# A change to a kernel

A Trainium2 kernel in raw Bass. Each change is traced through the code before it is run; then its result is given, and at the end why.

## The inputs

From the reference program:

~~~python
D_MODEL = 1024
BATCH = 1
SEQ = 1024
DEPTH = 2
DEC_BATCH = 8
DEC_SEQ = 8
PAST_LEN = 4096
PAGE_SIZE = 128
HEAD_DIM = 64
NSA_HEADS = 12
NSA_KV_HEADS = 2
NSA_GROUP = NSA_HEADS // NSA_KV_HEADS
NSA_WIDTH = NSA_HEADS * HEAD_DIM
NSA_KV_WIDTH = NSA_KV_HEADS * HEAD_DIM
CMP_BLOCK = 64
CMP_HIDDEN = 128
SLC_BLOCK = CMP_BLOCK
SLC_TOPN = 16
WINDOW = 512
Q_CHUNK = 64
FORCED_SCORE = 1e4
XATTN_HEADS = 4
XATTN_WIDTH = XATTN_HEADS * HEAD_DIM
N_MEM = 256
POOL_WINDOWS = (2, 4, 8, 16)
POOL_GROUPS = len(POOL_WINDOWS)
POOL_GROUP_DIM = 192
POOL_WIDTH = POOL_GROUPS * POOL_GROUP_DIM
POOL_STATE = max(POOL_WINDOWS) - 1
MIX_WIDTH = NSA_WIDTH + XATTN_WIDTH
NSA_IN_WIDTH = NSA_WIDTH + 6 * NSA_KV_WIDTH + 3 * NSA_HEADS + XATTN_WIDTH
POOL_IN_WIDTH = POOL_WIDTH + XATTN_WIDTH
D_FF = 2816
CONV_WIDTH = 3
REL_BUCKETS = 32
REL_MAX_DIST = 128
N_NSA_LAYERS = (DEPTH + 1) // 2
N_POOL_LAYERS = DEPTH // 2
EPS = 1e-6
NEG_INF = -1e30
kernel_name = 'nsa_pool_hybrid_decode_step'
~~~

The reference program's inputs, by name, type and shape:

~~~text
x_prompt: float32 [1, 1024, 1024]
x_sample: float32 [8, 8, 1024]
cache_nsa_kv: float32 [1, 320, 128, 4, 2, 64]
cache_nsa_win: float32 [1, 8, 512, 2, 2, 64]
cache_mem_kv: float32 [2, 8, 256, 2, 4, 64]
state_pool: float32 [1, 8, 15, 768]
state_ffn_conv: float32 [2, 8, 2, 5632]
page_table: int32 [8, 32]
mem_prompt: float32 [1, 256, 1024]
rel_bias: float32 [32, 12]
g_mix: float32 [2, 1024]
g_mem: float32 [2, 1024]
g_ffn: float32 [2, 1024]
w_in_nsa: float32 [1, 1024, 1828]
q_gain_nsa: float32 [1, 64]
k_gain_nsa: float32 [1, 64]
cmp_pos: float32 [1, 2, 64, 64]
cmp_w1: float32 [1, 2, 64, 64, 128]
cmp_b1: float32 [1, 2, 128]
cmp_w2: float32 [1, 2, 128, 64]
cmp_b2: float32 [1, 2, 64]
w_in_pool: float32 [1, 1024, 1024]
w_pool_grp: float32 [1, 4, 192, 192]
pool_scale: float32 [1, 768]
w_mem_kv: float32 [2, 1024, 512]
xq_gain: float32 [2, 64]
xk_gain: float32 [2, 64]
w_out: float32 [2, 1024, 1024]
w_up: float32 [2, 1024, 5632]
conv_w: float32 [2, 3, 5632]
conv_b: float32 [2, 5632]
w_down: float32 [2, 2816, 1024]
~~~

## The kernel

This version passes the check below. Parts that the changes do not touch are left out, as marked.

~~~python
from contextlib import ExitStack
import math
import numpy as np
import concourse.bass as bass
from concourse import mybir
F32 = mybir.dt.float32
F32R = mybir.dt.float32r
I32 = mybir.dt.int32
ALU = mybir.AluOpType
ACT = mybir.ActivationFunctionType
X = mybir.AxisListType.X
P = 128
D_MODEL = 1024
KC = D_MODEL // P
SEQ = 1024
# ... lines 16 to 24 left out
G, R = 2, 6
# ... lines 26 to 34 left out
XH = 4
NMEM = 256
DFF = 2816
FC = DFF // P
# ... lines 39 to 54 left out
KH = KC // 2
BLOCKS = 7
RING = 4
QUARTERS = 6
PAIRS = (3, 3, 3, 2)
SPACE = 3 * 2 * KC * P + 2 * KH * P + KH * P
ROWS_UP = KH * BLOCKS
EXT = 2 + TE + B * (2 + L)
Y_AT = -(-2 * EXT // 8) * 8
CHUNK = -(-TH // P)
UP_PLACE = (0, 1, 6, 3, 4, 2, 5)
DOWN_SLOTS = (8, 4, 5, 3, 2, 6, 7, 0, 1)
SUM_ORDER = (3, 4, 2, 6)
DOWN_ORDER = tuple(range(BLOCKS))
GATED_ORDER = (3, 2, 4, 6), (3, 4, 6, 2)
JOINT_PARTS = (0,)
Z_Q, Z_KS, Z_KW, Z_XQ, Z_KC, Z_VC, Z_VS, Z_VW, Z_GATE = 0, 6, 7, 8, 10, 11, 12, 13, 14
NZ = 15
NORMED = 10
WHOLE = NORMED + 2
def pairs(eng, n, body, between=None):
    if between:
        body(0, 0, 0)
        body(1, 0, 1)
        between()
    if n // 2:
        with eng.Fori(1 if between else 0, n // 2) as j:
            body(j * 2, j, 0)
            body(j * 2 + 1, j, 1)
    if n % 2:
        body(n - 1, n // 2, 0)
def rest_of_pairs(eng, n, body, done):
    if done == 0:
        pairs(eng, n, body)
    else:
        if done == 1:
            body(1, 0, 1)
        with eng.Fori(1, n // 2) as j:
            body(j * 2, j, 0)
            body(j * 2 + 1, j, 1)
        if n % 2:
            body(n - 1, n // 2, 0)
class Kernel:
    def __init__(self, nc, ctx, ins, outs):
        self.nc, self.ctx, self.ins, self.outs = nc, ctx, ins, outs
        self.made, self.at = 0, {}
        self.sems_of, self.sems = None, []
        self.cleared = []
    def sb(self, ctx, name, shape, dtype=F32):
        self.made += 1
# ... lines 105 to 110 stand in the diff
        for s in sems:
            self.nc.gpsimd.sem_clear(s)
        self.cleared = sems
    def sem(self, ctx, name):
        if self.sems_of is not ctx:
            self.sems_of, self.sems = ctx, []
            ctx.callback(self.retire, self.sems)
        self.made += 1
        self.sems.append(self.nc.alloc_semaphore(f"{name}_{self.made}"))
        return self.sems[-1]
def wait_apart(k, eng, sem, value):
    eng.wait_ge(sem, value)
    eng.sem_inc(k.passed, 1)
LOOKUP = 32
HELD = -(-T // (2 * (CB // 2) * G * 2))
def load_pages(k, sp, b, pages, dst, loaded):
    with sp.Fori(0, PAGES // LOOKUP) as i:
        _, found = k.nc.values_load_multi_w_load_instructions(
            k.cst["page_table"][0:1, bass.ds(b * PAGES + i * LOOKUP, LOOKUP)], engines=(mybir.EngineType.SP,),
            min_val=0, max_val=k.n_pages - 1, skip_runtime_bounds_check_because="VectorE clamped the table to the pages that exist")
        for x in range(LOOKUP):
            sp.dma_start(dst[:, bass.ds(i * LOOKUP + x, 1), :].rearrange("p a n -> p (a n)"), pages[found[x]]).then_inc(loaded, 16)
def load_some_pages(k, eng, kind, b, a, e, pages, dst, loaded):
    _, found = k.nc.values_load_multi_w_load_instructions(
        k.cst["page_table"][0:1, b * PAGES + a:b * PAGES + e], engines=(kind,), min_val=0, max_val=k.n_pages - 1,
        skip_runtime_bounds_check_because="VectorE clamped the table to the pages that exist")
    for x in range(a, e):
        eng.dma_start(dst[:, x, :], pages[found[x - a]]).then_inc(loaded, 16)
def bank_set(k, s):
    return k.ps[:, 3 * s:3 * s + 3, :].rearrange("p b n -> p (b n)")[:, 0:T]
def cut_set(k, s):
    return k.ps[:, CUTS * s:CUTS * s + CUTS, 0:CUT]
def in_cuts(ap):
    return ap.rearrange("p (b n) -> p b n", b=CUTS)
def with_banks(k, s, *aps):
    split = (CUTS - 1) * CUT
    full = [ap[:, 0:split].rearrange("p (b n) -> p b n", n=CUT) for ap in aps]
    return ((*full, cut_set(k, s)[:, 0:CUTS - 1, :]),
            (*(ap[:, split:TE] for ap in aps), cut_set(k, s)[:, CUTS - 1, 0:TE - split]))
def samples(ap):
    return ap[:, SEQ:TE].rearrange("p (b q) -> p b q", b=B)
def load_constants(k, octx, names):
    for n in names:
        k.cst[n] = k.sb(octx, n, CONSTANTS[n])
    with ExitStack() as ctx:
        loaded = k.sem(ctx, "constants_loaded")
        block = ctx.enter_context(k.nc.Block())
        @block.sync
        def _(sp):
            for n in names:
                sp.dma_start(k.cst[n][:], k.ins[n]).then_inc(loaded, 16)
            sp.wait_ge(loaded, 16 * len(names))
def bias_views(k, area):
    flat = area[:, :, :, :].rearrange("p a b n -> p (a b n)")
    used = [0]
    def take(shape):
        n = math.prod(shape)
        used[0] += n
        names = "abc"[:len(shape)]
        return flat[:, used[0] - n:used[0]].rearrange(f"p ({' '.join(names)}) -> p {' '.join(names)}", **dict(zip(names, shape)))
# ... lines 171 to 178 left out
    def __init__(self, k, ctx, x, out, gain, room, loaded=None):
# ... lines 180 to 201 left out
        for done, cols, src, after in ((self.tail_rooted, slice(SEQ, T), self.tail(), self.tail_summed),
                                       (self.rooted, slice(0, SEQ), self.body(), self.summed)):
# ... lines 204 to 260 left out
class Weights:
    def __init__(self, k, ctx, name, cols, over=None):
# ... lines 263 to 265 left out
        else:
            self.whole, self.high, self.low = (
                k.nc.alloc_sbuf_tensor_at(n, [P, 2, cols], kind, offset=k.at[over.name] + 8 * cols * i) for i, (n, kind) in enumerate(kinds))
# ... lines 269 to 318 left out
def project(k, name, w, w_src, n, terms, make_tokens, read, following=(), late_load=None, next_w=None, part_following=True, norm=None):
# ... lines 320 to 417 left out
def first_stage(k, ctx, w, x, x_loaded, parts, z, gain, clamped, rows_loaded):
# ... lines 419 to 424 left out
    def cut(t, at, shape):
        n = math.prod(shape)
        flat = t[:, :, :].rearrange("p a n -> p (a n)")[:, at:at + n]
        return flat.rearrange("p (a b) -> p a b", a=shape[0])
    def over(t, at, name, shape, kind):
        return nc.alloc_sbuf_tensor_at(name, [P, *shape], kind, offset=k.at[t.name] + 4 * at)
# ... lines 431 to 477 left out
    def keys_bank(layer, ch):
        return k.ps[:, 4 * layer + ch, 0:NMEM]
# ... lines 480 to 525 left out
    def _(pe):
# ... lines 527 to 537 left out
        def products(layer, i):
# ... lines 539 to 542 left out
            for ch in range(2):
                at = slice(ch * P, (ch + 1) * P)
                for n, (a, b) in enumerate(((wh, mh), (wh, ml), (wl, mh))):
                    pe.matmul(keys_bank(layer, ch), a[:, at], b, start=i == 0 and n == 0, stop=i == KC - 1 and n == 2)
# ... lines 547 to 691 left out
def front(k, z, zs, spare, comp_k, comp_v, w1, gates, rows_loaded):
# ... lines 693 to 702 left out
    with ExitStack() as ctx:
# ... lines 704 to 803 left out
        def _(pe):
# ... lines 805 to 820 left out
            def hidden_layer(b, between=()):
# ... lines 822 to 825 left out
                todo = list(between)
# ... lines 827 to 851 left out
            def own_move(x):
# ... lines 853 to 855 left out
                for lp in range(2):
                    src = z[:, Z_KC + kv, 0:SEQ].rearrange("p (n l) -> p l n", l=2)[:, lp, :]
                    last = pe.matmul(k.ps[lp * HD:(lp + 1) * HD, 7, :], c["ident"][:, g * HD:(g + 1) * HD], src, start=True, stop=True)
                last.then_inc(own_moved, 1)
            def turn_values(i):
                if i >= 2:
                    pe.wait_ge(values_copied, i - 1)
                for t in range(4):
                    at = (4 * (i % 2) + t) * P
                    last = pe.transpose(k.ps[:, 6 + i % 2, t * P:(t + 1) * P], z[:, Z_VS + i // 2, at:at + P], c["ident"][:, :])
# ... lines 866 to 870 left out
            for t in range(QT):
                last = pe.transpose(k.ps[:, 2 + 5 * (t // 4), (t % 4) * P:(t % 4 + 1) * P], z[:, Z_GATE, t * P:(t + 1) * P], c["ident"][:, :])
# ... lines 873 to 965 left out
                    at = PAGES // 2 + (m - 1) * 4
                    load_half(1, at, at + 4)
            act.wait_ge(head_summed, NORMED)
            act.activation(in_cuts(head_rstd), head_sums, ACT.Sqrt, bias=c["head_bias"][:, 0:1], scale=c["head_scale"][:, 0:1]).then_inc(head_rooted, 1)
            act.activation(z[:, Z_GATE, :], z[:, Z_GATE, :], ACT.Sigmoid).then_inc(gates_on, 1)
            act.wait_ge(head_inverted, 1)
            act.wait_ge(parts_cleared, 1)
            act.activation(rstd_parts[0:HN, 0, :], head_rstd, ACT.Copy).then_inc(head_rounded, 1)
            act.wait_ge(bias_ready, 1)
            for b in range(B):
                cols = QP if b < B - 1 else WIDE
                act.wait_ge(hidden, b + 1)
                if b >= 2:
                    act.wait_ge(mapped, b - 1)
                for kv in range(2):
                    last = act.activation(hid[:, b % 2, kv, 0:cols].rearrange("p (g a c) -> p a g c", g=G, c=2),
                                          hidden_bank(b, kv, cols).rearrange("p (a g c) -> p a g c", g=G, c=2), ACT.Gelu_apprx_tanh, bias=bias[:, kv:kv + 1])
                last.then_inc(active, 1)
                if b + 2 < B:
                    load_half(b + 2)
            act.wait_ge(summed, 1)
            act.activation(rms[:, :], key_sums, ACT.Sqrt, bias=c["norm_bias"][:, Z_KS:Z_KS + 1],
                           scale=c["norm_scale"][:, Z_KS:Z_KS + 1]).then_inc(rooted, 1)
def prompt_attention(k, z, gates, area, comp_k, comp_v, mix):
    nc, c = k.nc, k.cst
    WK = WINDOW + P
    CUTW = 3 * P
    NEAR = 2 * P
    SMALL = 4 * P
    RING = 3
    PERIODS = [(i, x) for i in range(R) for x in range(QT // 2)]
    NP = len(PERIODS)
    AHEAD = 3
    SB, TB = 4, 2
    units = [(i, t) for i, x in PERIODS for t in (x, QT - 1 - x)]
    UN = len(units)
    with ExitStack() as ctx:
        sel_small = k.sb(ctx, "logits_selected_small", [P, RING, G, SMALL])
        win_small = k.sb(ctx, "logits_window_small", [P, RING, G, SMALL])
        sel_large = k.sb(ctx, "logits_selected_large", [P, RING - 1, G, SEQ])
        win_large = k.sb(ctx, "logits_window_large", [P, RING - 1, G, WK])
        lc = k.sb(ctx, "logits_blocks", [P, 2 * RING, G, NCP])
        mx = k.sb(ctx, "maxima", [P, 2 * RING, G * 3, 3])
        nmx = k.sb(ctx, "negated_maxima", [P, 2 * RING, G * 3])
        sums = k.sb(ctx, "sums", [P, 2 * RING, G * 3])
        coef = k.sb(ctx, "coefficients", [P, 2 * RING, G * 3])
        pt = k.sb(ctx, "probs_turned", [P, 4, 512])
        flat_z = z[:, :, :].rearrange("p a n -> p (a n)")
        def thirds(zt):
            third = zt[:, Z_KC:Z_GATE, :].rearrange("p a n -> p (a n)")
# ... lines 1016 to 1028 stand in the diff
        scored = k.sem(ctx, "scored")
        taken = k.sem(ctx, "scores_taken")
        biased = k.sem(ctx, "biased")
        exped = k.sem(ctx, "exped")
        scaled = k.sem(ctx, "probs_scaled")
        turned = k.sem(ctx, "turned")
        copied = k.sem(ctx, "turned_copied")
        valued = k.sem(ctx, "valued")
        placed = k.sem(ctx, "outputs_placed")
        block = ctx.enter_context(nc.Block())
        def slot(u):
            return u // 2 % RING * 2 + u % 2
        def selected(u):
            s = u // 2 % RING
            if u % 2 == 0:
                return sel_small[:, s, :, :]
            return sel_large[:, s, :, :] if s < RING - 1 else third_sel
        def window(u):
            s = u // 2 % RING
            if u % 2 == 0:
                return win_small[:, s, :, :]
            return win_large[:, s, :, :] if s < RING - 1 else third_win
        def to_turn(u, what):
            s = u // 2 % RING
            if what == "c":
                return turn_lc[:, slot(u), :, :]
            if u % 2 == 0:
                return (turn_sel_small if what == "s" else turn_win_small)[:, s, :, :]
            if s < RING - 1:
                return (turn_sel_large if what == "s" else turn_win_large)[:, s, :, :]
            return turn_third_sel if what == "s" else turn_third_win
        def widths(u):
            w = (units[u][1] + 1) * P
            return w, w if u % 2 == 0 else WK
        def group_list(u):
            t = units[u][1]
            first = 0 if u % 2 == 0 else t - 4
            every = [("s", y * P, y) for y in range(t + 1)]
            every += [("w", (y - first) * P, y) for y in range(first, t + 1)]
            every += [("c", 0, 0)]
            return [(u, every[y:y + 2]) for y in range(0, len(every), 2)]
        groups, ends = [], []
        for u in range(UN):
            groups += group_list(u)
            ends.append(len(groups))
        NGR = len(groups)
        NB = -(-NGR // 2)
        def phase_list(x):
            wl, ws = (QT - x) * P, (x + 1) * P
            first = wl - WK
            recent = ("large", ("keys", Z_KW, first, first + CUTW), [("edge", "w", 0, 0, P, 0), ("far", "w", P, P, CUTW - P, 1)])
            nearest = ("large", ("both", wl - NEAR, wl), [("near", "s", 0, wl - NEAR, NEAR, 2), ("near", "w", NEAR, CUTW, NEAR, 2)])
            oldest = min(CUTW, wl - NEAR) if x == 3 else {0: 2, 1: 1, 2: 2}[x] * P
            old = ("large", ("blocks", oldest), [("blocks", "c", 0, 0, NCP, 0), ("far", "s", NCP, 0, oldest, 0)])
            middle = [("large", ("keys", Z_KS, oldest, wl - NEAR), [("far", "s", 0, oldest, wl - NEAR - oldest, 1)])] if oldest < wl - NEAR else []
            def causal(branch, at):
                n = min(ws, NEAR)
                return [("near", branch, at + ws - n, ws - n, n, 0)] + ([("far", branch, at, 0, ws - n, 1)] if ws > n else [])
# ... lines 1087 to 1127 left out
        def _(pe):
# ... lines 1129 to 1137 left out
                return (flat_z[d, behind_blocks:behind_blocks + 2 * T].rearrange("p (s n) -> p s n", s=2)[:, :, 0:NCP + at[0]],
                        2 * (NCP + at[0]))
            def score(p, f):
                i, x = PERIODS[p]
                at = base[p] + f
                if at >= SB // G:
                    pe.wait_ge(taken, G * (at - SB // G + 1))
                query, what, _ = lists[p][f]
                t = x if query == "small" else QT - 1 - x
                for g in range(G):
                    d = group_rows(g)
                    keys, n = moving(d, what)
                    out_at = bank(at, g)[:, 0:n]
                    if "both" in what[0]:
                        out_at = out_at.rearrange("p (s n) -> p s n", s=2)
                    last = pe.matmul(out_at, z[d, i, t * P:(t + 1) * P], keys, start=True, stop=True)
                if f == 0 and x == 3:
                    for g in range(G):
                        d = group_rows(g)
                        last = pe.matmul(bank(at, g)[:, CUTW:CUTW + NCP], z[d, i, x * P:(x + 1) * P], flat_z[d, Z_KS * T - NCP:Z_KS * T], start=True, stop=True)
                last.then_inc(scored, 1)
            def turn(a):
                if a >= NGR:
                    return
                u, group = groups[a]
                if a == 0 or groups[a - 1][0] != u:
                    pe.wait_ge(scaled, u + 1)
                if a >= TB:
                    pe.wait_ge(copied, a - TB + 1)
                for y, (what, col, _) in enumerate(group):
                    src, w = to_turn(u, what), NCP if what == "c" else P
                    for g in range(G):
                        at_col = (2 * y + g) * P
                        last = pe.transpose(turned_bank(a)[0:w, at_col:at_col + P].bitcast(F32R), src[:, g, col:col + w], ident_r[:, :])
                last.then_inc(turned, 1)
            def values(a):
                if a >= NGR:
                    return
                u, group = groups[a]
                pe.wait_ge(copied, a + 1)
                first = a == 0 or groups[a - 1][0] != u
                if first and u >= 2:
                    pe.wait_ge(placed, u - 1)
                for y, (what, _, tile) in enumerate(group):
                    for g in range(G):
                        d = group_rows(g)
                        w, v = {"s": (P, k.vals[:, 0, tile, d]), "w": (P, k.vals[:, 1, tile, d]), "c": (NCP, comp_v[0:NCP, B, d])}[what]
                        last = pe.matmul(out(u)[d, :], v, pt[0:w, a % 4, (2 * y + g) * P:(2 * y + g + 1) * P],
                                         start=first and y == 0, stop=what == "c")
                if group[-1][0] == "c":
                    last.then_inc(valued, 1)
            for p, f in [(0, f) for f in range(len(lists[0]))] + [(1, f) for f in range(AHEAD)]:
                score(p, f)
            for j in range(-1, NB):
                if j >= 0:
                    for p, f in places.get(2 * j, ()):
                        score(p, f)
                turn(2 * j + 2)
                turn(2 * j + 3)
                if j >= 0:
                    for p, f in places.get(2 * j + 1, ()):
                        score(p, f)
                    values(2 * j)
                    values(2 * j + 1)
# ... lines 1202 to 1208 stand in the diff
            def far(h, n):
                return k.near_bias[:, h, 0:1].broadcast_to([P, n])
            def take(dst, src, bias, u, which, x):
                return dve.tensor_tensor_reduce(dst, src, bias, 1.0, LOWEST, ALU.add, ALU.max, mx[:, slot(u), which, x:x + 1])
            def blocks(u, at, g, col):
                i, t = units[u]
                return take(lc[:, slot(u), g, :], bank(at, g)[:, col:col + NCP], k.block_bias[:, i + g * R, 16 - 2 * t:32 - 2 * t], u, g * 3 + 2, 0)
            def lower(u):
                s = slot(u)
                dve.drain()
                dve.tensor_reduce(nmx[:, s, :], mx[:, s, :, :], X, ALU.max)
                dve.drain()
                dve.tensor_scalar(nmx[:, s, :], nmx[:, s, :], -1.0, None, ALU.mult)
                dve.drain()
                dve.tensor_tensor(lc[:, s, :, :], lc[:, s, :, :], nmx[:, s, 2:6:3].rearrange("p (g o) -> p g o", o=1).broadcast_to([P, G, NCP]),
                                  ALU.add).then_inc(biased, 1)
            def phase(p, f):
                at = base[p] + f
                small, large = 2 * p, 2 * p + 1
                i, x = PERIODS[p]
                dve.wait_ge(scored, at + 1)
                if f == 0:
                    if p == 2:
                        dve.wait_ge(rows_stored, 16)
                    if x < 2:
                        dve.memset(mx[:, slot(small), :, 1], LOWEST)
                        dve.drain()
                    elif x == 3:
                        dve.memset(mx[:, slot(large), 0:6:3, 1], LOWEST)
                        dve.drain()
                query, _, takes = lists[p][f]
                u = small if query == "small" else large
                for g in range(G):
                    h = i + g * R
                    b = bank(at, g)
                    for bias, branch, col, dst_at, n, piece in takes:
                        if bias == "blocks":
                            last = blocks(u, at, g, col)
                        else:
                            dst = selected(u) if branch == "s" else window(u)
                            add = {"near": near(h)[:, NEAR - n:NEAR] if n <= NEAR else None, "far": far(h, n), "edge": k.edge_bias[:, h, :]}[bias]
                            last = take(dst[:, g, dst_at:dst_at + n], b[:, col:col + n], add, u, g * 3 + (branch == "w"), piece)
                    if f == 0 and x == 3:
                        last = blocks(small, at, g, CUTW)
                    last.then_inc(taken, 1)
                if f + 1 < len(lists[p]) and query == "small" and lists[p][f + 1][0] == "large":
                    lower(small)
                elif f == len(lists[p]) - 1:
                    lower(large)
            def weigh(u):
# ... lines 1259 to 1380 left out
def sample_attention(k, octx, zs, comp_k, comp_v, mix, past, spare, past_spare, first, following):
# ... lines 1382 to 1394 left out
    with ExitStack() as ctx:
# ... lines 1396 to 1400 left out
        def in_spare(rows, *shape):
            at, used[0] = used[0], used[0] + math.prod(shape)
            names = "abc"[:len(shape)]
            return spare[0:rows, at:used[0]].rearrange(f"p ({' '.join(names)}) -> p {' '.join(names)}", **dict(zip(names, shape)))
# ... lines 1405 to 1485 left out
        def _(pe):
            w.start_pe(pe)
            ident = c["ident"]
            for _ in range(20):
                pe.transpose(k.ps[:, 7, 0:P], ident[:, :], ident[:, :])
# ... lines 1491 to 1500 left out
            for b in range(B):
                for v in range(2):
                    last = pe.transpose(k.ps[0:L, 4 + b // 2, (b % 2 * 2 + v) * P:(b % 2 * 2 + v + 1) * P], zs[:, Z_VS + v, of_sample(b)], ident[:, :])
# ... lines 1504 to 1510 left out
            for b in range(B):
                last = pe.transpose(k.ps[0:NCS, 3 * (b // 4), (b % 4) * ROWS:(b % 4 + 1) * ROWS], lc[:, b, :], ident[0:ROWS, 0:ROWS])
# ... lines 1513 to 1531 left out
            def turn(b, n):
# ... lines 1533 to 1538 left out
                for x, (what, col, w, _) in enumerate(turn_groups[n]):
                    src = ls[b % 2] if what == "s" else lw[0:ROWS, b % 2, :]
                    last = pe.transpose(k.ps[0:w, 4 + at % 2, x * ROWS:(x + 1) * ROWS], src[:, col:col + w], ident[0:ROWS, 0:ROWS])
# ... lines 1542 to 1560 left out
            def turn_back(b):
# ... lines 1562 to 1564 left out
                pe.transpose(k.ps[:, 3, 0:ROWS], os_[:, :], ident[0:ROWS, 0:ROWS]).then_inc(back, 1)
# ... lines 1566 to 1639 left out
        def _(dve):
# ... lines 1641 to 1660 left out
            for ch, add in ((0, k.row_tail[:, P:P + L]), (1, k.row_window[:, WINDOW:WIN])):
                dve.tensor_tensor(newl[:, :, ch, :], scores[:, :, ch, :], add.rearrange("p (o q) -> p o q", o=1).broadcast_to([ROWS, B, L]), ALU.add)
# ... lines 1663 to 1724 left out
                dve.reciprocal(cf[:, b, :], sums[:, b, :])
                dve.drain()
                dve.tensor_tensor(cf[:, b, 0:1], cf[:, b, 0:1], co[:, b, 2:3], ALU.mult)
                dve.tensor_tensor(cf[:, b, 1:2], cf[:, b, 1:2], co[:, b, 1:2], ALU.mult)
                dve.drain()
                dve.wait_ge(valued, b + 1)
                dve.scalar_tensor_tensor(out=os_[:, :], in0=outputs(b, 1), scalar=cf[:, b, 1:2], in1=oc[:, b, :], op0=ALU.mult, op1=ALU.add)
                dve.drain()
                dve.scalar_tensor_tensor(out=os_[:, :], in0=outputs(b, 0), scalar=cf[:, b, 0:1], in1=os_[:, :], op0=ALU.mult,
                                         op1=ALU.add).then_inc(combined, 1)
            def place(b):
                dve.wait_ge(back, b + 1)
                for g in range(G):
                    rows = slice(g * HD, (g + 1) * HD)
                    last = dve.tensor_copy(mix[rows, 0:R, SEQ + b * L:SEQ + (b + 1) * L],
                                           k.ps[rows, 3, g * GR:(g + 1) * GR].rearrange("p (r q) -> p r q", r=R))
                last.then_inc(placed, 1)
            for u in range(NS):
                take(0, u)
            for b in range(B):
                def ahead(u):
                    if b + 1 < B:
                        take(b + 1, u)
                copy(dve, b, 0)
                ahead(0)
                ahead(1)
                if b:
                    combine(b - 1)
                ahead(2)
                for n in range(2, NG):
                    if n % 2 == 0:
                        copy(dve, b, n)
                    if n == 6 and b:
                        place(b - 1)
                    ahead(n + 1)
            combine(B - 1)
            place(B - 1)
    w.finish_stage(0, following)
    return w
def memory_attention(k, layer, xq, mix_out, past=None, ahead=0, reload=None):
    nc, c = k.nc, k.cst
    NB4 = 4
    STEPS = QT + B // NB4
    with ExitStack() as ctx:
        keys = k.sb(ctx, "sample_mem_keys", [P, B, 2, NMEM])
        vals = k.sb(ctx, "sample_mem_values", [P, B, 2, 2 * P])
        qd = k.sb(ctx, "mem_queries_diagonal", [P, 2, B, XH, L])
        pr = k.sb(ctx, "mem_probs", [P, 2, XH * NMEM])
        mx = k.sb(ctx, "mem_maxima", [P, 2, XH])
        sums = k.sb(ctx, "mem_sums", [P, 2, XH])
# ... lines 1775 to 1780 stand in the diff
        maxed = k.sem(ctx, "mem_maxed")
        exped = k.sem(ctx, "mem_exped")
        turned = k.sem(ctx, "mem_turned")
        first_copied = k.sem(ctx, "mem_first_half_copied")
        second_copied = k.sem(ctx, "mem_second_half_copied")
        valued = k.sem(ctx, "mem_valued")
        normed = k.sem(ctx, "mem_normed")
        back = k.sem(ctx, "mem_turned_back")
        stored = k.sem(ctx, "mem_mixed")
        reloaded = k.sem(ctx, "tokens_reloaded")
        block = ctx.enter_context(nc.Block())
        @block.sync
        def _(sp):
            sp.dma_start(keys[:], k.ins["cmem_k"][layer].rearrange("b p n -> p b n").rearrange("p b (c n) -> p b c n", c=2)).then_inc(loaded, 16)
            sp.dma_start(vals[:], k.ins["cmem_v"][layer].rearrange("b p n -> p b n").rearrange("p b (c n) -> p b c n", c=2)).then_inc(loaded, 16)
            for b in range(ahead):
                past.load(k, sp, b)
            if reload:
                sp.dma_start(reload[0][:], reload[1]).then_inc(reloaded, 16)
                sp.wait_ge(reloaded, 16)
        def score_view(n):
            return k.ps[:, 2 * (n % 2):2 * (n % 2) + 2, :].rearrange("p b n -> p (b n)")
        def head_at(y):
            return 2 * (y % 2) + y // 2
        def turns_before(n, x):
            return 2 * n + x if n <= QT else QT + n + x
        def halves_of(n):
            return 2 if n < QT else 1
        VALUES, BACK = 6, 7
        @block.tensor
        def _(pe):
            def score(n):
                if n >= STEPS:
                    return
                if n >= 2:
                    pe.wait_ge(exped, n - 1)
                sv = score_view(n)
                if n < QT:
                    for y in range(XH):
                        h = head_at(y)
                        rows = slice((h % 2) * HD, (h % 2 + 1) * HD)
                        last = pe.matmul(sv[:, y * NMEM:(y + 1) * NMEM], xq[rows, h // 2, n * P:(n + 1) * P],
                                         k.mem_k[rows, layer, h // 2, :], start=True, stop=True)
                else:
                    if n == QT:
                        pe.wait_ge(placed, 1)
                        pe.wait_ge(loaded, 32)
                    for x in range(NB4):
                        b = (n - QT) * NB4 + x
                        for ch in range(2):
                            last = pe.matmul(sv[32 * x:32 * x + 32, 0:NMEM], qd[:, ch, b, :, :].rearrange("p h q -> p (h q)"),
                                             keys[:, b, ch, :], start=ch == 0, stop=ch == 1)
                last.then_inc(scored, 1)
            def turn(n, x):
                if n >= STEPS or x >= halves_of(n):
                    return
                if x == 0:
                    pe.wait_ge(exped, n + 1)
                    if n >= 1:
                        pe.wait_ge(first_copied, n)
# ... lines 1841 to 1847 stand in the diff
                    return
                pe.wait_ge(first_copied if x == 0 else second_copied, n + 1)
                if x == 0 and n >= 1:
                    pe.wait_ge(normed, n)
                s = 2 * (n % 2) + x
                if n < QT:
                    for hh in range(2):
                        h = head_at(2 * x + hh)
                        for mt in range(2):
                            last = pe.matmul(k.ps[:, VALUES, h * HD:(h + 1) * HD], pt[:, s, (2 * hh + mt) * P:(2 * hh + mt + 1) * P],
                                             k.mem_v[:, layer, mt, h * HD:(h + 1) * HD], start=mt == 0, stop=mt == 1)
                else:
                    for xx in range(NB4):
                        b = (n - QT) * NB4 + xx
                        for mt in range(2):
                            last = pe.matmul(k.ps[32 * xx:32 * xx + 32, VALUES, 0:2 * P], pt[:, s, mt * P + 32 * xx:mt * P + 32 * xx + 32],
                                             vals[:, b, mt, :], start=mt == 0, stop=mt == 1)
                if x + 1 == halves_of(n):
                    last.then_inc(valued, 1)
            def turn_back(n):
                pe.wait_ge(normed, n + 1)
# ... lines 1869 to 1875 stand in the diff
            turn(0, 0)
            turn(0, 1)
            score(2)
            for n in range(STEPS):
                turn(n + 1, 0)
                values(n, 0)
                turn(n + 1, 1)
                if n >= 1:
                    turn_back(n - 1)
                values(n, 1)
                score(n + 3)
            turn_back(STEPS - 1)
        @block.vector
        def _(dve):
            def maximum(n):
                if n >= STEPS:
                    return
                dve.wait_ge(scored, n + 1)
                heads = XH if n < QT else 1
                if n >= 2:
                    dve.wait_ge(exped, n - 1)
                dve.tensor_reduce(mx[:, n % 2, 0:heads], score_view(n)[:, 0:heads * NMEM].rearrange("p (h n) -> p h n", h=heads), X, ALU.max)
                dve.drain()
                dve.tensor_scalar(mx[:, n % 2, 0:heads], mx[:, n % 2, 0:heads], -1.0, None, ALU.mult).then_inc(maxed, 1)
            def copy_first(n):
                if n >= STEPS:
                    return
                heads, w = (XH, 512) if n < QT else (1, 2 * P)
                dve.wait_ge(exped, n + 1)
                dve.reciprocal(rs[:, n % 4, 0:heads], sums[:, n % 2, 0:heads])
                dve.wait_ge(turned, turns_before(n, 0) + 1)
                if n >= 2:
                    dve.wait_ge(valued, n - 1)
                dve.tensor_copy(pt[:, 2 * (n % 2), 0:w], k.ps[:, 4, 0:w]).then_inc(first_copied, 1)
            def norm(n):
                dve.wait_ge(valued, n + 1)
                if n >= 2:
                    dve.wait_ge(back, n - 1)
                dve.drain()
                if n < QT:
                    dve.tensor_tensor(o[:, n % 2, :].rearrange("p (a b d) -> p a b d", a=2, b=2), k.ps[:, VALUES, 0:2 * P].rearrange("p (a b d) -> p a b d", a=2, b=2),
                                      rs[:, n % 4, :].rearrange("p (b a o) -> p a b o", a=2, o=1).broadcast_to([P, 2, 2, HD]), ALU.mult).then_inc(normed, 1)
                else:
                    dve.tensor_scalar(o[:, n % 2, :], k.ps[:, VALUES, 0:2 * P], rs[:, n % 4, 0:1], None, ALU.mult).then_inc(normed, 1)
            maximum(0)
            maximum(1)
            dve.memset(qd[:], 0.0)
            dve.drain()
            for h in range(XH):
                rows = slice((h % 2) * HD, (h % 2 + 1) * HD)
                dve.tensor_copy(qd[rows, h // 2, :, h, :], samples(xq[rows, h // 2, :]))
            dve.drain().then_inc(placed, 1)
            copy_first(0)
            maximum(2)
            for n in range(STEPS):
                copy_first(n + 1)
                norm(n)
                maximum(n + 3)
        @block.scalar
        def _(act):
            def place(n):
                act.wait_ge(back, n + 1)
                if n < QT:
                    last = act.activation(mix_out[:, :, n * P:(n + 1) * P], k.ps[:, BACK, 0:2 * P].rearrange("p (c n) -> p c n", c=2), ACT.Copy)
                else:
                    for h in range(XH):
                        rows = slice((h % 2) * HD, (h % 2 + 1) * HD)
                        src = k.ps[rows, BACK, (h // 2) * P:(h // 2 + 1) * P].rearrange("p (b h q) -> p b h q", b=NB4, h=XH)[:, :, h, :]
                        b0 = (n - QT) * NB4
                        last = act.activation(samples(mix_out[rows, h // 2, :])[:, b0:b0 + NB4, :], src, ACT.Copy)
                last.then_inc(stored, 1)
            def exponentials(n):
                if n >= STEPS:
                    return
                heads = XH if n < QT else 1
                act.wait_ge(maxed, n + 1)
                if n >= 2:
                    act.wait_ge(turned, turns_before(n - 1, 0))
                    act.wait_ge(first_copied, n - 1)
                for h in range(heads):
                    last = act.activation(pr[:, n % 2, h * NMEM:(h + 1) * NMEM], score_view(n)[:, h * NMEM:(h + 1) * NMEM],
                                          ACT.Exp, bias=mx[:, n % 2, h:h + 1], accum_out=sums[:, n % 2, h:h + 1])
                last.then_inc(exped, 1)
            def copy_second(n):
                if n >= QT:
                    return
                act.wait_ge(turned, turns_before(n, 1) + 1)
                if n >= 2:
                    act.wait_ge(valued, n - 1)
                act.activation(pt[:, 2 * (n % 2) + 1, :], k.ps[:, 5, :], ACT.Copy).then_inc(second_copied, 1)
            exponentials(0)
            exponentials(1)
            copy_second(0)
            for n in range(STEPS):
                exponentials(n + 2)
                copy_second(n + 1)
                if n >= 1:
                    place(n - 1)
            place(STEPS - 1)
def pooled_input(k, w, w_src, x, x_saved, mix, xn, following):
# ... lines 1976 to 1985 left out
    with ExitStack() as ctx:
# ... lines 1987 to 1995 left out
        at = [0]
# ... lines 1997 to 2034 left out
        def windows(ch):
            return (POOLW[ch],) if ch < groups else POOLW[2 * (ch - groups):2 * (ch - groups) + 2]
# ... lines 2037 to 2079 left out
        def _(pe):
# ... lines 2081 to 2085 left out
            def group(n):
# ... lines 2087 to 2095 left out
                for y, ch in enumerate(of):
                    ph, pl = parts_of(order.index(ch))
# ... lines 2098 to 2138 left out
        def _(dve):
# ... lines 2140 to 2158 left out
            def sums(n):
                ch = order[n]
                widths = windows(ch)
# ... lines 2162 to 2174 left out
                dve.tensor_tensor(cp[:, PST:PST + 16], cp[:, PST:PST + 16], c["pool_counts"][:, ch, :], ALU.mult)
                dve.drain()
                share = c["pool_share"][:, ch:ch + 1]
# ... lines 2178 to 2220 left out
        def _(act):
# ... lines 2222 to 2238 left out
            for n, ch in enumerate(order):
# ... lines 2240 to 2242 left out
                act.activation(es[:, :, 0:PST], state[:, ch, :].rearrange("p (b n) -> p b n", b=B), ACT.Copy).then_inc(state_placed, 1)
                act.wait_ge(placed, n + 1)
                act.wait_ge(state_placed, n + 1)
                act.activation(tails[:, ch, 0:PST], ep[:, SEQ:EP], ACT.Copy)
                act.activation(tails[:, ch, PST:].rearrange("p (b n) -> p b n", b=B), es[:, :, L:ES], ACT.Copy).then_inc(tailed, 1)
# ... lines 2248 to 2266 left out
class FeedForwardSpace:
    def __init__(self, k, ctx, layer, space, x):
        self.k, self.layer, self.x = k, layer, x
        self.gain = k.cst["g_ffn"][:, layer, :]
        at = k.nc.sbuf_base
        def place(name, shape, kind=F32, offset=None):
            nonlocal at
            t = k.nc.alloc_sbuf_tensor_at(f"{name}_{layer}", [P, *shape], kind, offset=at if offset is None else offset)
            if offset is None:
                at += -(-4 * math.prod(shape) // 32) * 32
# ... lines 2277 to 2283 left out
        at = max(at, self.arena_at + 4 * 2 * max(PAIRS) * TE)
# ... lines 2285 to 2290 left out
        self.ring_high = place("weight_blocks_high", [RING, KH * P], F32R, offset=space_at + 2 * 4 * KC * P)
        self.ring_low = place("weight_blocks_low", [RING, KH * P], F32R, offset=space_at + 4 * 4 * KC * P)
        self.total = place("weight_sum", [KH * P], offset=space_at + 7 * 4 * KC * P)
        self.more_quarters = place("weight_quarters_more", [2, KH * P], offset=k.at[space.name] + 6 * 4 * KC * P)
        self.raw = place("tokens_unsplit", [ROWS_UP, TH], offset=self.tl_at)
# ... lines 2296 to 2298 left out
        self.sum_of_squares = place("sum_of_squares", [2, TH], offset=sums_at)[:, :, :]
# ... lines 2300 to 2347 left out
def feed_forward(k, layer, f, w, x, space, following=(), next_w=None, result=None, saved=None):
# ... lines 2349 to 2355 left out
    with ExitStack() as ctx:
        def over(name, at, shape, kind=F32):
            return nc.alloc_sbuf_tensor_at(f"{name}_{layer}", [P, *shape], kind, offset=at)
# ... lines 2359 to 2377 left out
        made = k.sem(ctx, "token_sums_made")
# ... lines 2379 to 2698 left out
        def _(act):
# ... lines 2700 to 2716 left out
            def round_sum(j):
                act.wait_ge(made, SUM_ORDER.index(j) + 1)
# ... lines 2719 to 2739 left out
            def edges(q, av):
                ch = q + av * FC
                products = ext[:, av, 2 + SEQ:2 + TE].rearrange("p (b q) -> p b q", b=B)
                es = ext[:, av, 2 + TE:EXT].rearrange("p (b n) -> p b n", b=B)
                act.activation(es[:, :, 0:2], conv_state[:, ch, :].rearrange("p (b n) -> p b n", b=B), ACT.Copy)
                act.activation(es[:, :, 2:2 + L], products, ACT.Copy)
                act.activation(tails[:, ch, 0:2], ext[:, av, SEQ:SEQ + 2], ACT.Copy)
                act.activation(tails[:, ch, 2:].rearrange("p (b n) -> p b n", b=B), products[:, :, L - 2:L], ACT.Copy)
            def tap(q, av):
                ch = q + av * FC
# ... lines 2750 to 2756 left out
                else:
                    act.wait_ge(made, 4)
                    act.wait_ge(up_split, 1)
                edges(q, av)
                act.activation(y[:, av, :], ext[:, av, 2:2 + TE], ACT.Identity, bias=conv_b[:, ch:ch + 1],
                               scale=conv_w[:, 2, ch:ch + 1]).then_inc(tapped, 1)
# ... lines 2763 to 2846 left out
        def _(dve):
# ... lines 2848 to 2854 left out
            for h in range(2):
                dve.tensor_tensor(spread[:, h, 0:full].rearrange("p (a n) -> p a n", n=P),
                                  c["ident"][:, :].rearrange("p (o n) -> p o n", o=1).broadcast_to([P, CHUNK - 1, P]),
                                  root[:, h, 0:CHUNK - 1].rearrange("p (a o) -> p a o", o=1).broadcast_to([P, CHUNK - 1, P]), ALU.mult)
                dve.tensor_scalar(spread[:, h, full:TH], c["ident"][:, 0:TH - full], root[:, h, CHUNK - 1:CHUNK], None, ALU.mult).then_inc(inverted, 1)
# ... lines 2860 to 2901 left out
            difference(x1, x2, x1, made)
            dve.tensor_tensor(x2, x4, x2, ALU.subtract).then_inc(made, 1)
            wait_product(dve, 0, 5)
            difference(t2_raw, x4, x1, made)
            difference(x3, x3, t2_raw, made)
# ... lines 2907 to 3030 left out
CONSTANTS = dict(
    page_table=[1, B * PAGES],
    ident=[P, P], ones=[P, P], halves=[P, P], edge_mask=[P, P], block_mask=[P, 32],
# ... lines 3034 to 3053 left out
        k.ps = ctx.enter_context(nc.psum_tensor("banks", [P, 8, 512], F32))
# ... lines 3055 to 3135 left out
    at = np.concatenate([g * PG + np.arange(P) for g in groups] + [g * PG + np.arange(P, PG) for g in groups])
    return at, np.array(POOLW)[at // PG]
def shape_constants():
    f = np.float32
    eye = np.eye(P, dtype=f)
    out = dict(ident=eye, ones=np.ones((P, P), f), halves=np.kron(np.eye(2), np.ones((HD, HD))).astype(f))
# ... lines 3142 to 3182 left out
def lay_out(a):
# ... lines 3184 to 3186 left out
    def chunks(w, cols=None, m=P, kchunks=None):
        kk = w.shape[0] // P
        return con(w.reshape(kk, P, -1, m).transpose(2, 1, 0, 3).reshape(-1, P, kk * m))
    def feature(g):
        return con(g.reshape(g.shape[0], -1, P).transpose(2, 0, 1))
# ... lines 3192 to 3242 left out
    n = cache.shape[0]
# ... lines 3244 to 3257 left out
def kernel(**inputs):
# ... lines 3259 to 3263 left out
    ins = {n: nc.dram_tensor(f"in_{n}", v.shape, mybir.dt.from_np(v.dtype), kind="ExternalInput").ap() for n, v in arrays.items()}
    outs = {n: nc.dram_tensor(f"out_{n}", s, F32, kind="ExternalOutput").ap() for n, s in _OUTS.items()}
    decoder(nc, ins, outs, a["cache_nsa_kv"].shape[1])
# ... lines 3267 to 3270 left out
    at = {s: c - Z_KS for s, c in enumerate((Z_KC, Z_VC, Z_KS, Z_VS, Z_KW, Z_VW))}
# ... lines 3272 to 3286 left out
~~~

## The check

Each version is built for the chip and then run in the instruction-level simulator with its race detector on. The run must end, and the outputs must be finite and agree with the reference within bounds. A version can fail by a data race, a semaphore race, a deadlock, NaN or inf, wrong values, a read of memory that it has not written, or a refusal by the build. The simulator fills memory that was never written with NaN and refuses most reads of bytes that still belong to an earlier tile.

## Change 1, to the kernel above

~~~diff
--- before.py
+++ after.py
@@ -105,6 +105,9 @@
         t = ctx.enter_context(self.nc.sbuf_tensor(f"{name}_{self.made}", shape, dtype))
         self.at[t.name] = self.nc.sbuf_base - 4 * math.prod(shape[1:])
         return t
+    def moved_by_bits(self, name, t):
+        self.made += 1
+        return self.nc.alloc_sbuf_tensor_at(f"{name}_to_turn_{self.made}", list(t.shape), F32R, offset=self.at[t.name])
     def retire(self, sems):
         for s in self.cleared:
             self.nc.release_semaphore(s)
@@ -1016,13 +1019,11 @@
             return (third[:, 0:G * SEQ].rearrange("p (g n) -> p g n", g=G),
                     third[:, G * SEQ:G * (SEQ + WK)].rearrange("p (g n) -> p g n", g=G))
         third_sel, third_win = thirds(z)
-        def moved_by_bits(name, t):
-            return nc.alloc_sbuf_tensor_at(name + "_to_turn", list(t.shape), F32R, offset=k.at[t.name])
         turn_sel_small, turn_win_small, turn_sel_large, turn_win_large, turn_lc = (
-            moved_by_bits(name, t) for name, t in (("selected_small", sel_small), ("window_small", win_small), ("selected_large", sel_large),
+            k.moved_by_bits(name, t) for name, t in (("selected_small", sel_small), ("window_small", win_small), ("selected_large", sel_large),
                                                    ("window_large", win_large), ("blocks", lc)))
-        turn_third_sel, turn_third_win = thirds(moved_by_bits("z", z))
-        ident_r = k.sb(ctx, "ident_rounded", [P, P], F32R)
+        turn_third_sel, turn_third_win = thirds(k.moved_by_bits("z", z))
+        ident_r = k.moved_by_bits("ident", c["ident"])
         rows_stored = k.sem(ctx, "rows_stored")
         stored = k.sem(ctx, "windows_stored")
         tails_loaded = k.sem(ctx, "bias_tails_loaded")
@@ -1202,7 +1203,6 @@
         @block.vector
         def _(dve):
             dve.memset(mx[:], LOWEST)
-            dve.tensor_copy(ident_r[:, :], c["ident"][:, :])
             dve.drain()
             def near(h):
                 return k.near_bias[:, h, :]
@@ -1775,6 +1775,7 @@
         rs = k.sb(ctx, "mem_rsums", [P, 4, XH])
         pt = k.sb(ctx, "mem_probs_turned", [P, 4, 512])
         o = k.sb(ctx, "mem_out", [P, 2, 2 * P])
+        turn_pr, turn_o, ident_r = (k.moved_by_bits(name, t) for name, t in (("mem_probs", pr), ("mem_out", o), ("ident", c["ident"])))
         loaded = k.sem(ctx, "mem_rows_loaded")
         placed = k.sem(ctx, "mem_queries_placed")
         scored = k.sem(ctx, "mem_scored")
@@ -1841,7 +1842,7 @@
                 elif n >= 1:
                     pe.wait_ge(second_copied, n)
                 for y in range(4 if n < QT else 2):
-                    last = pe.transpose(k.ps[:, 4 + x, y * P:(y + 1) * P], pr[:, n % 2, (4 * x + y) * P:(4 * x + y + 1) * P], c["ident"][:, :])
+                    last = pe.transpose(k.ps[:, 4 + x, y * P:(y + 1) * P].bitcast(F32R), turn_pr[:, n % 2, (4 * x + y) * P:(4 * x + y + 1) * P], ident_r[:, :])
                 last.then_inc(turned, 1)
             def values(n, x):
                 if x >= halves_of(n):
@@ -1869,7 +1870,7 @@
                 if n >= 1:
                     pe.wait_ge(stored, n)
                 for ch in range(2):
-                    last = pe.transpose(k.ps[:, BACK, ch * P:(ch + 1) * P], o[:, n % 2, ch * P:(ch + 1) * P], c["ident"][:, :])
+                    last = pe.transpose(k.ps[:, BACK, ch * P:(ch + 1) * P].bitcast(F32R), turn_o[:, n % 2, ch * P:(ch + 1) * P], ident_r[:, :])
                 last.then_inc(back, 1)
             score(0)
             score(1)
~~~

### Trace

1. The hunks in order.
 - `Kernel` gains `moved_by_bits`: it bumps `self.made` and calls `alloc_sbuf_tensor_at` with dtype F32R at `self.at[t.name]`.
 - `prompt_attention`: the local helper goes, and the seven users call the method. `ident_r` changes from a `k.sb` tile of [P, P] F32R to a view over `c["ident"]`.
 - Its vector block loses `dve.tensor_copy(ident_r[:, :], c["ident"][:, :])`. The memset of `mx` and the drain stay.
 - `memory_attention`: three new views, `turn_pr`, `turn_o` and `ident_r`.
 - Its `turn`: banks 4 and 5, `.bitcast(F32R)` output, `turn_pr` input, `ident_r` identity.
 - Its `turn_back`: bank 7, the same three substitutions with `turn_o`.
 - No semaphore, wait or increment line is altered.

2. Do the views land on the right bytes? `sb` records `self.at[t.name] = self.nc.sbuf_base - 4 * math.prod(shape[1:])`, so the start is right if the tile's size needs no padding at its end. `ident` is [P, P]: 512 bytes per partition. `pr` is [P, 2, 1024], since `XH * NMEM` is 4 × 256: 8192 bytes. `o` is [P, 2, 256]: 2048 bytes. All are multiples of 32, and F32R is 4 bytes wide, so index for index the views match.

3. Does each tile have an entry in `at`? `pr` and `o` are made by `k.sb`, and so is `c["ident"]`, with `ident=[P, P]` in `CONSTANTS`. The prompt tiles are also from `k.sb`, and `z` was looked up in the same way under `k.at[t.name]` before. The lookup is the same dictionary, now called `self.at`.

4. Could two views take one name? `memory_attention` has a `layer` argument and `ident` is now viewed in several places. The name is `f"{name}_to_turn_{self.made}"` and `self.made` rises on each call, so two calls never share a suffix. The generator in `memory_attention` is unpacked into three targets from three pairs, and the one in `prompt_attention` into five from five.

5. Who writes `ident_r` now? Under the new name, nothing. Its bytes are written under `ident` by a DMA in `first_stage`, and `sp.wait_ge(late_loaded, 16 * len(late))` holds that block until all have landed. The old `memory_attention` lines read `c["ident"][:, :]` at the same places, so the tile is live there. In `prompt_attention`, the removed copy itself read `c["ident"]`. The content is `np.eye(P)`: zeros and ones.

6. Does the removed copy take an order away? No wait belonged to it. It was the second vector instruction, followed by `dve.drain()`. The first PE reader of `ident_r` is `turn(0)`, behind `pe.wait_ge(scaled, u + 1)`. With the copy gone, PE reads a constant that no vector instruction here writes. The drain still separates `memset(mx)` from the first `take`.

7. Is the allocation disturbed? `prompt_attention` loses 512 bytes per partition, and `memory_attention` allocates views over existing tiles only after all its printed `k.sb` calls. Space cannot grow by this.

8. Are the new transposes legal? The Trainium skill's PSUM page says that transposes write the input dtype uncast, so the output's dtype has to be the input's. Input `turn_pr` is F32R, `ident_r` F32R, output `k.ps[...]` bitcast from F32 to F32R: same width, one 128-column slice each. `prompt_attention` has exactly this form in `turned_bank(a)[0:w, at_col:at_col + P].bitcast(F32R), src[:, g, col:col + w], ident_r[:, :]`. In bank 4 the four slices fill 4 × 128 × 4 = 2048 bytes, one bank; bank 7 uses 1024 bytes.

9. Would the build want F32R operands written by a rounding instruction? The old code copied `ident` into an F32R tile, which raises the question, and now `pr` is written as F32 by `act.activation(pr[:, n % 2, ...], ACT.Exp, ...)` and `o` as F32 by `dve.tensor_tensor`. In the prompt, `take` writes `selected(u)` in F32, but whether `weigh` rewrites those bytes through `to_turn` is left out. The Trainium skill does not say that such a rule exists for transposes. This stays a residual risk of refusal, without a printed line to support a failure.

10. Are the values kept? A transpose is out = in.T against an identity of exact ones; the uncast write in step 8 supports bit movement. Should the engine round instead, the softmax numbers in `pr` and the outputs in `o` would lose low bits; no page gives F32R's mantissa. The prompt already passes its probabilities this way, though `o` is a result and not a probability.

11. Order of the memory reads, at first, middle and last trips. QT = 8, since `SEQ` is 1024 and tiles are 128, and `STEPS` = 8 + 8/4 = 10.
 - `turn(0, 0)` waits `exped >= 1`, incremented by the last Exp of n = 0.
 - `turn(5, 0)` waits `exped >= 6` and `first_copied >= 5`, so bank 4 was emptied. `turn(5, 1)` waits `second_copied >= 5`.
 - `turn(9, 0)` waits `exped >= 10`; y runs 0 and 1, columns 0 to 255 of `pr[:, 1]`, which the single head wrote. Nothing unwritten is read.
 - Rewriting `pr[:, 0]` at n = 2 waits `turned >= turns_before(1, 0)` = 2, so both transposes of n = 0 have completed.

12. `o` likewise: `turn_back(n)` waits `normed >= n + 1` and, for n ≥ 1, `stored >= n`. `norm(n)` for n ≥ 2 waits `back >= n - 1`, which is the transpose of n − 2 in the same half. At n = 9: `back >= 8`, meeting n = 7's increment, the last user of half 1. The views cover the same bytes, so these waits also order accesses by address.

13. Do later readers see the bits correctly? `copy_first` and `copy_second` read `k.ps[:, 4, ...]` and `k.ps[:, 5, :]` as F32, and `place` reads bank 7 as F32. The `values` matmuls into bank 6 open with `start=mt == 0`, so no accumulation relies on what a transpose left in the bits of banks 4, 5 or 7.

14. Weighing. The riskiest new access is the F32R read of `pr` and `o` written as F32, with the identity under a name nothing writes. Bytes and order are closed by the `self.at` line, `pe.wait_ge(exped, n + 1)` and `pe.wait_ge(normed, n + 1)`; the form of the instruction is that of the prompt's `turn`. What remains is a possible producer check (refusal) and, behind it, rounding. No printed line leads to either, so a pass is forecast.

Verdict before the run: it passes the check (chance of passing: 80 in 100).

### Result

The version read memory that it had not written, or went out of bounds.

~~~text
RuntimeError: Attempt to read data for sbuf tensor ident_to_turn_144_3976 (id: 82) accessed memory that's potentially conflicting with
  - ident_5 (line 105, 
~~~

## Trying a fix

The message, cut after `ident_5 (line 105,`, says that a read under `ident_to_turn_144_3976` touches bytes of `ident_5`. The name comes from `moved_by_bits`; the 144 is its `self.made` suffix. `first_stage` writes those bytes only as `c["ident"]`, the tile made in `sb`. `ident_r = k.moved_by_bits("ident", c["ident"])` and the removed `tensor_copy` leave the view without a writer of its own. The same slip stands in `memory_attention` for `ident_r`; `turn_pr` and `turn_o` are read there too, while Exp writes `pr` and `norm` writes `o`. A repair has to let one tile be both written and read as F32R. F32R tiles for `pr` and `o`, and a copied identity in both stages, do that without renaming the constant that later F32 transposes still read.

~~~diff
--- before.py
+++ after.py
@@ -1024,5 +1024,5 @@
                                                    ("window_large", win_large), ("blocks", lc)))
         turn_third_sel, turn_third_win = thirds(k.moved_by_bits("z", z))
-        ident_r = k.moved_by_bits("ident", c["ident"])
+        ident_r = k.sb(ctx, "ident_rounded", [P, P], F32R)
         rows_stored = k.sem(ctx, "rows_stored")
         stored = k.sem(ctx, "windows_stored")
@@ -1204,4 +1204,5 @@
         def _(dve):
             dve.memset(mx[:], LOWEST)
+            dve.tensor_copy(ident_r[:, :], c["ident"][:, :])
             dve.drain()
             def near(h):
@@ -1770,11 +1771,11 @@
         vals = k.sb(ctx, "sample_mem_values", [P, B, 2, 2 * P])
         qd = k.sb(ctx, "mem_queries_diagonal", [P, 2, B, XH, L])
-        pr = k.sb(ctx, "mem_probs", [P, 2, XH * NMEM])
+        pr = k.sb(ctx, "mem_probs", [P, 2, XH * NMEM], F32R)
         mx = k.sb(ctx, "mem_maxima", [P, 2, XH])
         sums = k.sb(ctx, "mem_sums", [P, 2, XH])
         rs = k.sb(ctx, "mem_rsums", [P, 4, XH])
         pt = k.sb(ctx, "mem_probs_turned", [P, 4, 512])
-        o = k.sb(ctx, "mem_out", [P, 2, 2 * P])
-        turn_pr, turn_o, ident_r = (k.moved_by_bits(name, t) for name, t in (("mem_probs", pr), ("mem_out", o), ("ident", c["ident"])))
+        o = k.sb(ctx, "mem_out", [P, 2, 2 * P], F32R)
+        ident_r = k.sb(ctx, "mem_ident_rounded", [P, P], F32R)
         loaded = k.sem(ctx, "mem_rows_loaded")
         placed = k.sem(ctx, "mem_queries_placed")
@@ -1843,5 +1844,5 @@
                     pe.wait_ge(second_copied, n)
                 for y in range(4 if n < QT else 2):
-                    last = pe.transpose(k.ps[:, 4 + x, y * P:(y + 1) * P].bitcast(F32R), turn_pr[:, n % 2, (4 * x + y) * P:(4 * x + y + 1) * P], ident_r[:, :])
+                    last = pe.transpose(k.ps[:, 4 + x, y * P:(y + 1) * P].bitcast(F32R), pr[:, n % 2, (4 * x + y) * P:(4 * x + y + 1) * P], ident_r[:, :])
                 last.then_inc(turned, 1)
             def values(n, x):
@@ -1871,5 +1872,5 @@
                     pe.wait_ge(stored, n)
                 for ch in range(2):
-                    last = pe.transpose(k.ps[:, BACK, ch * P:(ch + 1) * P].bitcast(F32R), turn_o[:, n % 2, ch * P:(ch + 1) * P], ident_r[:, :])
+                    last = pe.transpose(k.ps[:, BACK, ch * P:(ch + 1) * P].bitcast(F32R), o[:, n % 2, ch * P:(ch + 1) * P], ident_r[:, :])
                 last.then_inc(back, 1)
             score(0)
@@ -1919,4 +1920,5 @@
                 else:
                     dve.tensor_scalar(o[:, n % 2, :], k.ps[:, VALUES, 0:2 * P], rs[:, n % 4, 0:1], None, ALU.mult).then_inc(normed, 1)
+            dve.tensor_copy(ident_r[:, :], c["ident"][:, :])
             maximum(0)
             maximum(1)
~~~

Every F32R operand of the new transposes is now written under the name that is read. The new identity copy precedes the drain in `maximum(0)`, whose last instruction raises `maxed`; `exped` carries that order to `turn(0, 0)`. Two risks remain: `memory_attention` needs 512 more bytes per partition, with its space total not printed, and F32R writes may round probabilities and outputs beyond the bounds. Both are judged less likely than a pass. Chance of passing: 62 in 100.

The patched version passed the check.

The run confirms that F32R tiles and a copied identity in both stages pass the check, the patched version not having been run on a chip. It removes the refused read and gives up the shared identity, at 512 bytes per partition in each stage. For the identity it only quiets the check: PE reads the same zeros and ones, from a copy. "A repair has to let one tile be both written and read as F32R" is too wide for `pr` and `o`: no run shows their views refused.

## Why change 1 failed

The rule that decides is the checker's, given in the statement of the check: most reads of bytes that still belong to an earlier tile are refused. Before the change, `dve.tensor_copy(ident_r[:, :], c["ident"][:, :])` protected the prompt's transposes, because it wrote a separate tile under the name that PE reads; `memory_attention` read `c["ident"]` itself.

A second tensor over a tile's bytes need not be refused as such: the passing kernel already reads views made by its local helper. Whether `weigh` writes them under their own names is in left-out lines. `ident_r` of change 1 is written by nothing under its own name. Whether the views of `pr` and `o`, written only under the old names, would be refused too is not shown.

On a chip the fault looks harmless (not run): the DMAs are awaited in full, which the Trainium skill's DMA page takes as landed, and the bytes are exact zeros and ones. Only the checker objects.

The trace in hindsight. Step 5 went wrong. It asked who writes `ident_r` and answered "Under the new name, nothing", which was the fault, then closed on the bytes having landed under `ident` and the tile being live. Arrival and lifetime do not decide whose bytes they are. The statement of the check was never applied to this view. Step 1 also miscounted: the local helper had six users, and the seventh call of the method is the new identity view.

The passing kernel's copy into a separate tile was a sign; step 6 treated its removal only as a question of order.

Step 14 named the identity among the riskiest accesses but closed it with `pe.wait_ge(exped, n + 1)` and `pe.wait_ge(normed, n + 1)`, which order `pr` and `o`, and with the `self.at` line, which gives only an address. The message is not the refusal of an F32 producer that step 9 raised, and the patched version does not test that risk, since it writes `pr`, `o` and both identity copies as F32R. It does bear on step 10: writing `pr` and `o` as F32R stayed within the bounds.

To carry over. When a change replaces a copied tile by a second tensor laid over an existing one, check under which name the bytes are written and under which they are read; in this simulator bytes written only under the first tensor's name may still belong to it.
